# A change to a kernel

A Trainium2 kernel in raw Bass. Each change is traced through the code before it is run; then its result is given, and at the end why.

## The inputs

From the reference program:

~~~python
D_MODEL = 2048
BATCH = 1
SEQ = 256
DEPTH = 2
DEC_BATCH = 8
DEC_SEQ = 1
PAST_LEN = 2048
PAGE_SIZE = 128
N_A_LAYERS = DEPTH // 2
N_B_LAYERS = DEPTH - N_A_LAYERS
RMS_EPS = 1e-6
D_POOL = D_MODEL
POOL_WINDOWS = (2, 4, 8, 16)
N_POOL_GROUPS = len(POOL_WINDOWS)
POOL_GROUP_DIM = D_POOL // N_POOL_GROUPS
POOL_STATE = max(POOL_WINDOWS) - 1
HEAD_DIM = 128
DIL_PATTERNS = ((128, 1), (512, 4), (2048, 16))
N_DIL_GROUPS = len(DIL_PATTERNS)
HEADS_PER_GROUP = D_MODEL // 256
N_KV_HEADS = HEADS_PER_GROUP // 2
KV_DIM = N_KV_HEADS * HEAD_DIM
DIL_BLOCK = 128
MAX_WINDOW = max(w for w, _ in DIL_PATTERNS)
N_MEM = 256
MEM_HEADS = 4
MEM_HEAD_DIM = 128
MEM_DIM = MEM_HEADS * MEM_HEAD_DIM
D_FF = -(-8 * D_MODEL // (3 * 256)) * 256
kernel_name = 'yoco_pool_dilated_mem_decoder_step'
~~~

The reference program's inputs, by name, type and shape:

~~~text
x_prompt: float32 [1, 256, 2048]
x_sample: float32 [8, 1, 2048]
mem_prompt: float32 [1, 256, 2048]
state_pool: float32 [1, 8, 15, 2048]
cache_win_k: float32 [8, 2048, 4, 128]
cache_win_v: float32 [8, 2048, 4, 128]
cache_mem_k: float32 [2, 8, 256, 4, 128]
cache_mem_v: float32 [2, 8, 256, 4, 128]
norm_mix: float32 [2, 2048]
norm_mem_q: float32 [2, 2048]
norm_mem_kv: float32 [2, 2048]
norm_ffn: float32 [2, 2048]
pool_w_in: float32 [1, 2048, 2048]
pool_w_group: float32 [1, 4, 512, 512]
pool_scale: float32 [1, 2048]
pool_w_out: float32 [1, 2048, 2048]
norm_kv: float32 [2048]
w_k_shared: float32 [2048, 512]
w_v_shared: float32 [2048, 512]
dil_w_q: float32 [1, 2048, 3072]
dil_w_o: float32 [1, 1024, 2048]
mem_w_q: float32 [2, 2048, 512]
mem_w_k: float32 [2, 2048, 512]
mem_w_v: float32 [2, 2048, 512]
mem_w_o: float32 [2, 512, 2048]
ffn_w_gate: float32 [2, 2048, 5632]
ffn_w_up: float32 [2, 2048, 5632]
ffn_w_down: float32 [2, 5632, 2048]
norm_final: float32 [2048]
~~~

## The kernel

This version passes the check below. Parts that the changes do not touch are left out, as marked.

~~~python
from contextlib import ExitStack
import numpy as np
import concourse.bass as bass
from concourse import mybir
F32 = mybir.dt.float32
F32R = mybir.dt.float32r
ALU = mybir.AluOpType
ACT = mybir.ActivationFunctionType
AX = mybir.AxisListType
P = 128
D = 2048
DC = D // P
TP = 256
TS = 8
T = TP + TS
# ... lines 16 to 29 left out
BLK = 2048
# ... lines 31 to 46 left out
N0, G0 = {}, {}
# ... lines 48 to 53 left out
TURN0, _t = {}, 0
for _name, _nb, _ni in PHASES:
    if _nb == 0:
        TURN0[_name] = _t
        _t += _ni
CACHED = [(("mem", 0), 7), (("mem", 1), 8), (("x", 0), 11), (("x", 1), 12), (("x", 2), 13), (("state", 0), 14)]
# ... lines 60 to 71 left out
GEN = {"memkv0": 0, "mix0": 1, "memq0": 2, "ffn0": 3, "kv": 4, "mix1": 5, "memq1": 6, "ffn1": 7}
# ... lines 73 to 78 left out
XHI = {"memkv0": 0, "mix0": 1}
# ... lines 80 to 82 left out
STAT = {"mem": 1, "mix0": 2, "memq0": 3, "ffn0": 4, "kv": 5, "memq1": 6, "ffn1": 7, "final": 8}
def trunk(nc, a, o):
    (y_p, y_s, pool_p, pool_s, wk_p, wv_p, k_s, v_s, mem_k_p, mem_v_p) = o
    ctx = ExitStack()
    with ctx:
        def sb(name, shape, dt=F32):
            return ctx.enter_context(nc.sbuf_tensor(name, shape, dt))
        def sem(name):
            return ctx.enter_context(nc.semaphore(name))
        with nc.sbuf_tensor("whi", [P, NSPLIT, BLK], F32R) as whi:
            pass
        whi_flat = sb("whi_flat", [P, NSPLIT, BLK])
        with nc.sbuf_tensor("wlo", [P, NSPLIT, BLK], F32R) as wlo:
            pass
        raw = sb("raw", [P, NSPLIT, BLK])
        kx = sb("kx", [P, 2 * BLK])
        x = sb("x", [P, DC, T])
        with nc.sbuf_tensor("xs", [P, DC, 2, T], F32R) as xs:
            pass
        xs_flat = sb("xs_flat", [P, DC * 2 * T])
# ... lines 103 to 107 left out
        att = sb("att", [P, 16 * T])
# ... lines 109 to 115 left out
        ones = sb("ones", [P, P])
        gains = sb("gains", [P, 176])
        R = sb("R", [P, T])
# ... lines 119 to 122 left out
        ssqc = sb("ssqc", [P, 6])
        memT = kx[:, :].rearrange("p (m t) -> p m t", m=DC)
        tmp = sb("tmp", [P, 2360])
        qd = att[:, 0:12 * T].rearrange("p (a g h t) -> p a g h t", a=2, g=NG, h=2)
        qm = att[:, 0:4 * T].rearrange("p (h t) -> p h t", h=NH_MEM)
        def KTb(b):
            home, at = ((att, 0), (kx, 0), (kx, 1548), (att, 1548))[b] if b < 4 else (xs_flat, (b - 4) * 1548)
            return home[:, at:at + 1548].rearrange("p (k j) -> p k j", k=12)
        def shared_rows(kind, b):
            late = (N0["do"] + 2) % NSPLIT, (N0["do"] + 3) % NSPLIT
            if kind == "dk":
                if b in (1, 2):
                    return kx[:, (b - 1) * 1548 + 12:b * 1548]
                return whi_flat[:, late[0], 0:1536] if b == 3 else xs_flat[:, (b - 4) * 1548 + 12:(b - 3) * 1548]
            if b < 3:
                return (raw[:, late[0], 0:1536], whi_flat[:, late[1], 0:1536], raw[:, late[1], 0:1536])[b]
            return xs_flat[:, 4 * 1548:4 * 1548 + 1536] if b == 3 else KTb(b - 4).rearrange("p k j -> p (k j)")[:, 0:1536]
        def KTm(b):
            home, at = ((kx, 0), (att, 4 * T), (kx, BLK), (hA_flat, 8 * T))[b // 2]
            return home[:, at + (b % 2) * 1024:at + (b % 2 + 1) * 1024].rearrange("p (h j) -> p h j", h=NH_MEM)
        QzD = att[:, 3168:3936].rearrange("p (g b k h) -> p g b k h", g=NG, b=TS, k=KVH)
        QzM = att[:, 3936:4064].rearrange("p (b h c) -> p b h c", b=TS, h=NH_MEM)
# ... lines 145 to 152 left out
        us2 = tmp[:, 2216:2232].rearrange("p (m b) -> p m b", m=2)
        invc = tmp[:, 2232:2296].rearrange("p (g t) -> p g t", g=4)
        stage = att[:, 0:1024]
        stage2 = att[:, 1024:2048]
        stage_m = tmp[:, 0:1024]
# ... lines 158 to 163 stand in the diff
            return (kx[:, 3096:3864], xs_flat[:, 7744:8128]) if h == NH - 1 else (S[:, 0:768], S[:, 768:1152])
        Pn = tmp[:, 1152:1536]
        PT = tmp[:, 1552:1936]
        Pm = tmp[:, 0:1024].rearrange("p (a q j) -> p a q j", a=2, q=2)
        PTm = tmp[:, 1024:1536].rearrange("p (k t) -> p k t", k=2)
# ... lines 169 to 180 left out
        acc = ctx.enter_context(nc.psum_tensor("acc", [P, 4, 512], F32))
        ab = ctx.enter_context(nc.psum_tensor("ab", [P, 4, 512], F32))
        ident_in, gains_in, mask_in = sem("ident_in"), sem("gains_in"), sem("mask_in")
        raw_in = [[sem(f"raw_in{i}_{half}") for half in range(2)] for i in range(NSPLIT)]
        hi_ready, lo_ready = sem("hi_ready"), sem("lo_ready")
        half_used = sem("half_used")
        turned = sem("turned")
        acc_free = sem("acc_free")
# ... lines 189 to 195 left out
        xhi_ready, rows_summed, diag_ready = sem("xhi_ready"), sem("rows_summed"), sem("diag_ready")
        silu_ready = sem("silu_ready")
        zeros_ready = sem("zeros_ready")
# ... lines 199 to 228 left out
        def weight_source(n):
            name = [p for p, nb, _ in PHASES if nb and N0[p] <= n][-1]
# ... lines 231 to 264 left out
        def cached(key, j=0):
            s = CACHED_SLOT[key]
            if key[0] == "mem":
                return hA_flat[:, key[1] * BLK:(key[1] + 1) * BLK]
            if key == ("x", 0):
                return tmp[:, 0:BLK]
            if key == ("x", 1):
                return kv_flat[:, 0:BLK]
            if key == ("x", 2):
                return mKT[0:2 * TS, 0, :, :].rearrange("p h t -> p (h t)")
            if key[0] == "state":
                return (mKT[:, 1, :, :], mV[:, 1, :, :])[j].rearrange("p c k -> p (c k)")
            if key[0][0] == "m":
                home, at = {5: (hA_flat, 8 * T), 9: (kv_flat, 0), 10: (kx, BLK)}.get(s, (xs_flat, s * BLK))
                return home[:, at:at + BLK]
            if key == ("dk", 0):
                return (mKT[:, 0, 0:2, :], mKT[:, 0, 2:4, :])[j].rearrange("p h t -> p (h t)") if j < 2 else mV[:, 0, 0, :]
            return shared_rows(*key)[:, j * MEMD:(j + 1) * MEMD]
        def load_cached(eng, key):
            kind, i = key
            done = cached_in[CACHED_SLOT[key]]
            if kind == "mem":
                eng.dma_start(cached(key), a["mem_prompt"][0, i * P:(i + 1) * P, :]).then_inc(done, 16)
            elif key == ("x", 0):
                eng.dma_start(cached(key), a["x_prompt"][0, 0:P, :]).then_inc(done, 16)
            elif key == ("x", 1):
                eng.dma_start(cached(key), a["x_prompt"][0, P:2 * P, :]).then_inc(done, 16)
            elif kind == "x":
                eng.dma_start(cached(key), a["x_sample"][:, 0, :].rearrange("b (h c) -> (b h) c", h=2)).then_inc(done, 16)
            elif kind == "state":
                rows = a["state_pool"][0].rearrange("b t c -> (b t) c")
                for j in range(2):
                    eng.dma_start(cached(key, j)[0:TS * NST, :], rows[:, 1024 * j:1024 * (j + 1)]).then_inc(done, 16)
# ... lines 298 to 301 left out
            else:
                src = a["cache_win_k" if kind == "dk" else "cache_win_v"][i].rearrange("t h d -> t (h d)")
                for g, d in enumerate(DILS):
                    rows = src[PAST - WIN_KEYS * d:PAST, :].rearrange("(p q) c -> p q c", q=d)[:, 0, :]
                    eng.dma_start(cached(key, g), rows).then_inc(done, 16)
        def cached_landed(eng, key):
            eng.wait_ge(cached_in[CACHED_SLOT[key]], CACHED_LAND[key])
        def landed(eng, n, half, more=0):
# ... lines 310 to 326 left out
        def _(eng):
# ... lines 328 to 392 left out
        def _(eng):
# ... lines 394 to 405 left out
            def root(k, width=T, cols=0):
                eng.wait_ge(stat_ready, k)
                if width:
                    last = nc.scalar.activation(std[:, 0:width], ab[:, 3, 0:width], ACT.Sqrt, bias=eps[:, :], scale=1.0 / D)
# ... lines 410 to 421 left out
            def side_copy(k, out):
                eng.wait_ge(side_turned, k + 1)
                rows, width = out.shape
                nc.scalar.copy(out, ab[0:rows, 0:2, :].rearrange("p b c -> p (b c)")[:, 0:width]).then_inc(side_free, 1)
            def copy_item(g, out, in_):
                eng.wait_ge(acc_free, g)
                nc.scalar.copy(out, in_).then_inc(acc_free, 1)
            def gain_column(gen, m):
                return GAIN["kv"][0] + m if gen == "kv" else GAIN[gen[:-1]][int(gen[-1])] + m
            def squares(gen, j, g):
                q = SQ0[gen]
                eng.wait_ge(acc_free, g + 1)
                if j > 1 or j and q:
                    eng.wait_ge(sq_added, 7 * q + j - 1)
                nc.scalar.activation((sq if j else ssq)[:, :, :], x[:, 2 * j:2 * j + 2, :], ACT.Square).then_inc(sq_ready, 1)
            def high_tiles(gen, m0, g=None):
                if g is not None:
                    eng.wait_ge(acc_free, g + 1)
                for m in (m0, m0 + 1):
                    c = gain_column(gen, m)
                    nc.scalar.activation(xs[:, m, 0, :], x[:, m, :], ACT.Copy, scale=gains[:, c:c + 1]).then_inc(xs_high, 1)
# ... lines 443 to 451 left out
            def memory_keys_turned(l, b):
                eng.wait_ge(kt_ready, KT0[f"m{l}"] + b + 1)
                src = ab[:, 0:2, :] if b < 4 else acc[:, 2 * (G0[f"mq{l}"] % 2):2 * (G0[f"mq{l}"] % 2) + 2, :]
                nc.scalar.copy(KTm(b).rearrange("p h j -> p (h j)"), src.rearrange("p b c -> p (b c)")).then_inc(kt_free, 1)
            def memory_queries(l):
# ... lines 457 to 460 left out
                root(STAT[f"memq{l}"])
# ... lines 462 to 464 left out
            def mem_attention(l):
# ... lines 466 to 471 left out
                def samples_exp(q):
                    softmax_exp([(PsM[:, q, :], acc[:, sc + q, 0:TP], 16 + q, 20 + q)])
# ... lines 474 to 485 left out
            def ffn(l):
                for part in range(3):
                    n, g, turns = N0[f"f{l}g{part}"], G0[f"f{l}g{part}"], PARTS[part] // 2
                    def turn(i):
                        hi(n + 2, 4 * i)
                        if part == 0 and isinstance(i, int):
                            root(STAT[f"ffn{l}"])
                            nc.scalar.preload_act_table(ACT.Silu)
                        hi(n + 3, 4 * i)
                        eng.wait_ge(acc_free, 2 * i + (g + 1))
# ... lines 496 to 505 left out
                        with eng.Fori(0, 4) as i:
                            for j in range(4):
                                hi(nd + 2 + j, 4 * i)
                        at[0] = nd + 18
                    else:
# ... lines 511 to 519 stand in the diff
                eng.wait_ge(rows_summed, 2 + 2 * c + half)
                nc.scalar.activation(ab[:, 2:4, :].rearrange("p b c -> p (b c)"),
                                     cached(("x", c))[:, half * 1024:(half + 1) * 1024], ACT.Square,
                                     accum_out=ssqc[:, 2 + 2 * half + c:3 + 2 * half + c]).then_inc(rows_summed, 1)
            def high_x(gen, m, src, width):
                c = GAIN[gen[:-1]][0 if gen == "memkv0" else int(gen[-1])] + m
                return nc.scalar.activation(xs[:, m, 0, 0:width], src, ACT.Copy, scale=gains[:, c:c + 1]).then_inc(xhi_ready, 1)
            eng.dma_start(ident[:, :], a["c_ident"]).then_inc(ident_in, 16)
            for j, name in enumerate(("norm_mem_kv", "norm_mix", "norm_mem_q", "norm_ffn")):
                eng.dma_start(gain_rows[32 * j:32 * (j + 1), 0:P], a[name].rearrange("l (m p) -> (l m) p", p=P)).then_inc(gains_in, 16)
            for j, name in enumerate(("norm_kv", "norm_final")):
# ... lines 531 to 545 stand in the diff
                if m % 4 == 3 and m < 12:
                    upto(1 + m // 4)
            eng.dma_start(mask[:, :, :], a["c_mask"]).then_inc(mask_in, 16)
            eng.dma_start(invc, a["c_inv"]).then_inc(mask_in, 16)
            root(STAT["mem"], TP)
            eng.wait_ge(rows_summed, 2)
            nc.scalar.activation(stdc[:, 0:2], ssqc[:, 0:2], ACT.Sqrt, bias=eps[:, :], scale=1.0 / D).then_inc(std_ready, 1)
            for m in range(DC):
                c = GAIN["memkv"][1] + m
                nc.scalar.activation((hA, hB)[m // 8][:, m % 8, 0, 0:TP], memT[:, m, :], ACT.Copy,
                                     scale=gains[:, c:c + 1]).then_inc(high_ready, 1)
            upto(N0["memk0"] + 1)
            eng.wait_ge(std_ready, STAT["mem"] + 1)
# ... lines 559 to 569 left out
            root(STAT["mix0"])
            upto(N0["grp"] + 1)
            for gi in range(4):
                upto(N0["grp"] + gi + 2)
                for j in range(2):
                    g = G0["grp"] + 2 * gi + j
                    eng.wait_ge(half_used, 2 * (N0["grp"] + gi) + 1 + j)
                    eng.wait_ge(acc_free, g)
                    for m in range(2):
                        c = GAIN["scale"][0] + 4 * gi + 2 * j + m
                        last = nc.scalar.activation(zF[:, 2 * gi + j, m, :], acc[:, 2 * (g % 2) + m, 0:T], ACT.Copy, scale=gains[:, c:c + 1])
                    last.then_inc(acc_free, 1)
# ... lines 582 to 593 left out
            root(STAT["kv"])
# ... lines 595 to 616 left out
            def dil_keys(b):
                if b in (0, 3):
                    eng.wait_ge(s_ready, NH_MEM + (NH - 2 if b == 0 else NH))
                for part in range(2):
                    g = gk + 2 * b + part
                    eng.wait_ge(turned, TURN0["dk"] + 2 * b + part + 1)
# ... lines 623 to 625 left out
                    copy_item(g, KTb(b)[:, 6 * part:6 * part + 6, 0:P],
                              acc[:, 2 * (g % 2):2 * (g % 2) + 2, :].rearrange("p b (s c) -> p (b s) c", c=P)[:, 0:6, :])
# ... lines 628 to 652 left out
            root(STAT["final"], 0, 3)
            for k in range(1, 6, 2):
                eng.wait_ge(turned, TURN0["y"] + k + 1)
# ... lines 656 to 660 left out
        def _(eng):
            mm = nc.tensor.matmul
# ... lines 663 to 666 left out
            def item_free(g, more=0):
                if g >= 2:
                    eng.wait_ge(acc_free, more + (g - 1))
            def products(out, s, col, tile, first, last):
                hi_, lo_ = tile
                w_hi, w_lo = whi[:, s, col:col + P], wlo[:, s, col:col + P]
                mm(out, w_hi, hi_, start=first, stop=False)
                mm(out, w_hi, lo_, start=False, stop=False)
                return mm(out, w_lo, hi_, start=False, stop=last)
            def xtile(k, width=T):
                return xs[:, k, 0, 0:width], xs[:, k, 1, 0:width]
            def htile(k, width=T):
                h, k = (hA, k) if k < 8 else (hB, k - 8)
                return h[:, k, 0, 0:width], h[:, k, 1, 0:width]
            def xs_wait(gen):
                return lambda k: eng.wait_ge(xs_ready, 16 * GEN[gen] + k + 1)
            def h_wait(base):
                return lambda k: eng.wait_ge(h_ready, base + k // 2 + 1) if k % 2 == 0 else None
            def pair_item(n, g, nb, tile, ready=None, nmore=0, gmore=0, width=T, after_first=None, halves=None):
                item_free(g, gmore)
                for i in range(nb):
                    for k in range(8):
                        if k % 4 == 0:
                            block_ready(n + i, k // 4, nmore)
                        if ready is not None:
                            ready(8 * i + k)
                        for m in range(2):
                            last = products(acc[:, 2 * (g % 2) + m, 0:width], (n + i) % NSPLIT, k * 256 + m * P,
                                            tile(8 * i + k, width), i == k == 0, i == nb - 1 and k == 7)
# ... lines 696 to 701 left out
            def pair_phase(name, items, nb, tile, ready=None, width=T, after_first=None):
                for j in range(items):
                    pair_item(N0[name] + nb * j, G0[name] + j, nb, tile, ready if j == 0 else None, width=width,
                              after_first=after_first if j == 0 else None)
            def pair_loop(name, turns, items, tile, ready=None):
                with eng.Fori(0, turns) as i:
                    for j in range(items):
                        pair_item(N0[name] + 2 * j, G0[name] + j, 2, tile, ready if j == 0 else None,
                                  nmore=2 * items * i, gmore=items * i)
            def quad_item(n, g, nb, tile, ready, after_first=None):
                for i in range(nb):
                    block_ready(n + i, 1)
                    for m in range(4):
                        if i == 0 and m % 2 == 0:
                            item_free(g + m // 2)
                        for k in range(4):
                            if m == 0 and ready is not None:
                                ready(4 * i + k)
                            last = products(acc[:, 2 * ((g + m // 2) % 2) + m % 2, 0:T], (n + i) % NSPLIT,
# ... lines 721 to 727 stand in the diff
                    s = (n + i) % NSPLIT
                    for k in range(4):
                        if k % 2 == 0:
                            eng.wait_ge(hi_ready, 2 * (n + i) + k // 2 + 1)
                        if ready is not None:
                            ready(4 * i + k)
                        w_hi = whi[:, s, k * 512:(k + 1) * 512]
                        for c in range(2):
                            x_hi, x_lo = (part[:, c * P:(c + 1) * P] for part in (tile or xtile)(4 * i + k))
                            mm(acc[:, 2 * (g % 2) + c, :], x_hi, w_hi, start=i == k == 0, stop=False)
                            mm(acc[:, 2 * (g % 2) + c, :], x_lo, w_hi, start=False, stop=False)
                    for k in range(4):
                        if k % 2 == 0:
                            eng.wait_ge(lo_ready, 2 * (n + i) + k // 2 + 1)
                        w_lo = wlo[:, s, k * 512:(k + 1) * 512]
                        for c in range(2):
                            x_hi = (tile or xtile)(4 * i + k)[0][:, c * P:(c + 1) * P]
# ... lines 745 to 751 stand in the diff
                    eng.wait_ge(side_free, k)
                for rows, j, n, src in parts:
                    last = nc.tensor.transpose(ab[0:rows, j // 4, (j % 4) * P:(j % 4) * P + n],
                                               src, ident[0:src.shape[0], 0:src.shape[0]])
                last.then_inc(side_turned, 1)
            def turn_item(g, parts):
                item_free(g)
                for rows, j, n, src in parts:
                    last = nc.tensor.transpose(acc[0:rows, 2 * (g % 2) + j // 4, (j % 4) * P:(j % 4) * P + n],
                                               src, ident[0:src.shape[0], 0:src.shape[0]])
                last.then_inc(turned, 1)
            def row_statistics(k, d, samples):
                eng.wait_ge(diag_ready, d)
                for c in range(2):
                    last = mm(ab[:, 3, c * P:(c + 1) * P], ones[:, :], sq_flat[:, c * P:(c + 1) * P], start=True, stop=True)
                if samples:
                    last = mm(ab[:, 3, TP:T], ones[:, :], ssq[:, 0, 0:TS], start=True, stop=True)
                last.then_inc(stat_ready, 1)
            def statistics(k):
                eng.wait_ge(sq_added, 7 * (k - 2))
                for m in range(2):
                    last = mm(ab[:, 3, 0:T], ones[:, :], ssq[:, m, :], start=m == 0, stop=m == 1)
                last.then_inc(stat_ready, 1)
            def final_statistics(of, first):
                for c in range(3):
                    tn = P if c < 2 else TS
                    for m in range(2):
                        last = mm(ab[0:tn, 3, 300 + c:301 + c], of[:, m, c * P:c * P + tn], ones[:, 0:1],
                                  start=first and c == m == 0, stop=not first and m == 1, skip_group_check=True)
                return last
            def mem_attention(l):
# ... lines 783 to 785 left out
                def scores(h):
                    eng.wait_ge(acc_free, g + h // 2 + 1)
# ... lines 788 to 791 left out
                    for q in range(2):
                        last = mm(ab[:, h % 2, q * TP:(q + 1) * TP], qm[:, h, q * P:(q + 1) * P], mKT[:, l, h, :],
# ... lines 794 to 802 left out
                def weigh(h):
# ... lines 804 to 806 left out
                    out = acc[:, vo + 1, 0:TP] if h % 2 else ab[:, 3, 0:TP]
                    for k in range(2):
                        last = mm(out, mV[:, l, k, h * P:(h + 1) * P], PTm[:, k, :], start=k == 0, stop=k == 1)
                    last.then_inc(o_ready, 1)
                def turn_keys(b):
                    key = (f"mk{l}", b // 2)
                    cached_landed(eng, key)
                    if b == 4:
                        eng.wait_ge(acc_free, g + 1)
                    elif b:
                        eng.wait_ge(kt_free, k0 + b)
                    rows = cached(key).rearrange("p (b k c) -> p b k c", b=2, k=2)
                    for h in range(NH_MEM):
                        for k in range(2):
                            j = 2 * h + k
                            dst = (ab[:, j // 4] if b < 4 else acc[:, sc + j // 4])[:, (j % 4) * P:(j % 4 + 1) * P]
                            last = nc.tensor.transpose(dst, rows[:, b % 2, k, h * P:(h + 1) * P], ident[:, :])
                    last.then_inc(kt_ready, 1)
                def sample_scores(q):
                    eng.wait_ge(qz_ready, l + 1)
                    eng.wait_ge(kt_free, k0 + TS)
                    for h in range(NH_MEM):
                        for b in range(4 * q, 4 * q + 4):
                            r = 32 * (b % 4)
                            last = mm(acc[r:r + NH_MEM, sc + q, 0:TP], QzM[:, b, h, :], KTm(b)[:, h, :],
# ... lines 832 to 839 left out
                def sample_values(q, between=None):
                    following(eng, pt_ready)
                    for i in range(2 * q, 2 * q + 2):
                        cached_landed(eng, (f"mv{l}", i))
                    for k in range(2):
                        for h in range(NH_MEM):
                            for b in range(4 * q, 4 * q + 4):
                                rows = cached((f"mv{l}", b // 2)).rearrange("p (b k c) -> p b k c", b=2, k=2)
                                r = 32 * (b % 4)
                                last = mm(acc[r:r + NH_MEM, vo + q, 0:P], PTzM[:, k, b, h, :],
# ... lines 850 to 857 left out
                pair_item(n, g, 2, xtile, xs_wait(f"memq{l}"), after_first=lambda: statistics(STAT[f"memq{l}"]),
# ... lines 859 to 880 left out
            def dil_scores(h):
                a_, hh, kv = (h // 2) % 2, h % 2, h // 2
                eng.wait_ge(acc_free, G0["dq"] + 3 * (h // 2) + 3)
# ... lines 884 to 887 left out
                for g in range(NG):
                    mm(ab[:, g // 2, (g % 2) * TP:(g % 2 + 1) * TP], qd[:, a_, g, hh, P:TP], KT[:, kv, 0:TP],
                       start=True, stop=True)
                for g in range(NG):
                    last = mm(ab[:, 2, g * P:(g + 1) * P], qd[:, a_, g, hh, 0:P], KT[:, kv, 0:P], start=True, stop=True)
# ... lines 893 to 900 left out
            def dil_out(h):
                following(eng, pt_ready)
                v = slice((h // 2) * P, (h // 2 + 1) * P)
                mm(ab[:, 3, 0:TP], V[:, 0, v], PT[:, 0:TP], start=True, stop=False)
                mm(ab[:, 3, P:TP], V[:, 1, v], PT[:, TP:TP + P], start=False, stop=True).then_inc(o_ready, 1)
            gk = G0["dk"]
            def dil_turn_keys(b):
                cached_landed(eng, ("dk", b))
                for part in range(2):
                    turn_item(gk + 2 * b + part, [(P, i, P, cached(("dk", b), j // 4)[:, (j % 4) * P:(j % 4 + 1) * P])
                                                  for i, j in enumerate(range(6 * part, 6 * part + 6))])
            def dil_sample_scores(q):
                eng.wait_ge(acc_free, gk + 8 * q + 8)
                if q == 0:
                    eng.wait_ge(s_free, NH)
                for g in range(NG):
                    for kv in range(KVH):
                        for b in range(4 * q, 4 * q + 4):
                            r = 32 * (b % 4)
                            last = mm(ab[r:r + NH, q, g * 129:(g + 1) * 129], QzD[:, g, b, kv, :], KTb(b)[:, KVH * g + kv, :],
# ... lines 921 to 928 left out
            def dil_sample_values(q, between=None):
# ... lines 930 to 932 left out
                for g in range(NG):
                    for kv in range(KVH):
                        for b in range(4 * q, 4 * q + 4):
                            if g == kv == 0:
                                cached_landed(eng, ("dv", b))
                            r = 32 * (b % 4)
                            last = mm(ab[r:r + NH, (3, 0)[q], 0:P], PTzD[:, g, b, kv, :],
                                      cached(("dv", b), g)[:, kv * P:(kv + 1) * P], start=g == kv == 0,
# ... lines 941 to 945 left out
            def dil_turn_outputs(q):
                following(eng, os_ready)
                nc.tensor.transpose(acc[:, q, 0:P], Os[:, q, :], ident[:, :]).then_inc(t_ready, 1)
# ... lines 949 to 971 left out
            eng.wait_ge(ones_ready, 1)
            for i in range(12):
                mm(acc[:, 3, 0:P], ones[:, :], ones[:, :], start=True, stop=True)
            eng.wait_ge(ident_in, 16)
            eng.wait_ge(zeros_ready, 1)
# ... lines 977 to 988 stand in the diff
                                           for c in range(2) for h in range(NH_MEM)])
            def turn_x(i):
                c, j = divmod(i, 2)
                cached_landed(eng, ("x", c))
                side_turn(SIDE["xt"] + i, [(P, m, P, cached(("x", c))[:, (8 * j + m) * P:(8 * j + m + 1) * P]) for m in range(8)])
            def turn_x_samples():
                cached_landed(eng, ("x", 2))
                side_turn(SIDE["xs"], [(P, m, 2 * TS, cached(("x", 2))[:, m * P:(m + 1) * P]) for m in range(8)])
            def turn_state(j):
# ... lines 998 to 1004 stand in the diff
                      halves={0: lambda: turn_x(3), 1: lambda: turn_state(0), 2: lambda: turn_state(1)})
            value_phase("memv1", htile, lambda k: eng.wait_ge(low_ready, k + 1), lambda: turn_memory_keys(0))
            pair_phase("memk1", 2, 2, htile, width=TP)
            pair_item(N0["win"], G0["win"], 2, xtile, xs_wait("mix0"),
                      after_first=lambda: row_statistics(STAT["mix0"], 2, True), halves={0: lambda: turn_memory_keys(1)})
# ... lines 1010 to 1019 left out
            def ffn(l):
                for part in range(3):
                    g_, d_ = f"f{l}g{part}", f"f{l}d{part}"
                    turns = PARTS[part] // 2
                    if part == 0:
                        pair_item(N0[g_], G0[g_], 2, xtile, xs_wait(f"ffn{l}"), after_first=lambda: statistics(STAT[f"ffn{l}"]))
# ... lines 1026 to 1044 left out
            pair_phase("ksh", 2, 2, xtile, xs_wait("kv"), after_first=lambda: statistics(STAT["kv"]))
            def turn_shared(k, of, g):
                eng.wait_ge(acc_free, g + 2)
# ... lines 1048 to 1056 left out
            for hp in range(4):
                for g in range(NG):
                    n, gi = N0["dq"] + 6 * hp + 2 * g, G0["dq"] + 3 * hp + g
                    first = (lambda hp=hp, g=g: steps[2 * g](2 * hp - 2)) if hp else None
                    pair_item(n, gi, 2, xtile, xs_wait("mix1") if hp == g == 0 else None, after_first=first,
# ... lines 1062 to 1068 left out
            for k in range(6):
# ... lines 1070 to 1079 left out
                elif k == 3:
                    eng.wait_ge(std_ready, STAT["final"] + 1)
# ... lines 1082 to 1085 left out
                for m in range(8):
                    last = nc.tensor.transpose((ab if c == 1 else acc)[0:rows, at + m // 4, (m % 4) * P:(m % 4 + 1) * P],
                                               xg[:, 8 * j + m, t0:t0 + rows], ident[:, :])
                last.then_inc(turned, 1)
        @block.vector
        def _(eng):
# ... lines 1092 to 1105 left out
            def banks(g, width=T):
                return acc[:, 2 * (g % 2):2 * (g % 2) + 2, 0:width]
            def columns(g):
                return acc[:, 2 * (g % 2):2 * (g % 2) + 2, :].rearrange("p b (s c) -> p (b s) c", c=P)
            def twice(ap):
                return ap.rearrange("p (o t) -> p o t", o=1).to_broadcast([P, 2, ap.shape[1]])
            def rms(k, width=T, cols=0, signal=None):
                eng.wait_ge(std_ready, k + 1)
                if width:
                    v.reciprocal(R[:, 0:width], std[:, 0:width])
# ... lines 1116 to 1121 left out
                eng.drain()
            def split_x(gain, m0, width=T):
                def dst(m, part):
                    return xs[:, m, part, 0:width]
                for m in (m0, m0 + 1):
                    v.tensor_scalar(dst(m, 0), x[:, m, 0:width], gains[:, gain + m:gain + m + 1], None, ALU.mult)
                eng.drain()
                for m in (m0, m0 + 1):
                    v.scalar_tensor_tensor(out=dst(m, 1), in0=x[:, m, 0:width], scalar=gains[:, gain + m:gain + m + 1],
                                           in1=dst(m, 0).bitcast(F32), op0=ALU.mult, op1=ALU.subtract).then_inc(xs_ready, 1)
            def low_tiles(gen, m0):
                for m in (m0, m0 + 1):
                    c = GAIN["kv"][0] + m if gen == "kv" else GAIN[gen[:-1]][int(gen[-1])] + m
                    eng.wait_ge(xs_high, XS0[gen] + m + 1)
                    v.scalar_tensor_tensor(out=xs[:, m, 1, :], in0=x[:, m, :], scalar=gains[:, c:c + 1],
                                           in1=xs[:, m, 0, :].bitcast(F32), op0=ALU.mult, op1=ALU.subtract).then_inc(xs_ready, 1)
            def add_x(g, m0):
                dst = x[:, m0:m0 + 2, :]
                v.tensor_tensor(dst, banks(g), dst, ALU.add).then_inc(acc_free, 1)
            def final_tiles(m0):
                eng.drain()
                for m in (m0, m0 + 1):
                    c = GAIN["final"][0] + m
                    last = v.tensor_scalar(xg[:, m, :], x[:, m, :], gains[:, c:c + 1], None, ALU.mult)
                last.then_inc(y_ready, 1)
            def split_h(h, t, src, tn=2):
                v.tensor_copy(h[:, t, 0, :], src)
                eng.drain()
                v.tensor_tensor(h[:, t, 1, :], src, h[:, t, 0, :].bitcast(F32), ALU.subtract).then_inc(h_ready, 1)
            side = ab[:, 0:2, :].rearrange("p b c -> p (b c)")
            side_columns = ab[:, 0:2, :].rearrange("p b (s c) -> p (b s) c", c=P)
            v.memset(ones[:, :], 1.0).then_inc(ones_ready, 1)
            v.memset(eps[:, :], EPS)
            v.memset(ab[:, :, :], 0.0).then_inc(zeros_ready, 1)
            def memory_turned(g, c, j):
# ... lines 1157 to 1167 stand in the diff
                eng.wait_ge(xhi_ready, 16 * XHI[gen] + m + 1)
                v.scalar_tensor_tensor(out=xs[:, m, 1, 0:width], in0=src, scalar=gains[:, c:c + 1],
                                       in1=xs[:, m, 0, 0:width].bitcast(F32), op0=ALU.mult, op1=ALU.subtract).then_inc(xs_ready, 1)
            def low_memory(m):
                h, k, c = (hA, hB)[m // 8], m % 8, GAIN["memkv"][1] + m
                eng.wait_ge(high_ready, m + 1)
                v.scalar_tensor_tensor(out=h[:, k, 1, 0:TP], in0=memT[:, m, :], scalar=gains[:, c:c + 1],
                                       in1=h[:, k, 0, 0:TP].bitcast(F32), op0=ALU.mult, op1=ALU.subtract).then_inc(low_ready, 1)
            def diagonals(c0):
# ... lines 1177 to 1182 stand in the diff
                return last
            def memory_keys(l, j):
                block_used(N0[f"memk{l}"] + 2 * j + 1)
                g = G0[f"memk{l}"] + j
                v.tensor_tensor(mKT[:, l, 2 * j:2 * j + 2, :], banks(g, TP), twice(R[:, 0:TP]), ALU.mult).then_inc(acc_free, 1)
            def memory_values(l):
                g = G0[f"memv{l}"]
                block_used(N0[f"memv{l}"] + 3)
                for c in range(2):
                    last = v.tensor_scalar(mV[:, l, c, :], acc[:, 2 * (g % 2) + c, :], Rc[:, c:c + 1], None, ALU.mult)
                last.then_inc(acc_free, 1)
# ... lines 1194 to 1204 left out
            def state_turned(j):
                eng.wait_ge(side_turned, SIDE["st"] + j + 1)
                for q in range(2):
                    w = 2 << (2 * j + q)
                    rows = side_columns[:, 4 * q:4 * q + 4, 0:TS * NST].rearrange("p s (b t) -> p s b t", t=NST)
                    last = v.tensor_reduce(wsum[:, 8 * j + 4 * q:8 * j + 4 * q + 4, :], rows[:, :, :, NST - (w - 1):NST],
                                           AX.X, ALU.add)
                last.then_inc(side_free, 1)
# ... lines 1213 to 1222 stand in the diff
            upto(N0["memk0"])
            memory_values(0)
            x_samples_turned()
            upto(N0["memk0"] + 1)
            x_turned(0)
# ... lines 1228 to 1235 left out
            eng.wait_ge(stat_ready, STAT["mem"])
            diagonals(2)
            squares = sq_flat[:, TP:TP + P].rearrange("p (m b) -> p m b", b=TS)
            v.tensor_tensor(squares, x[:, :, TP:T], x[:, :, TP:T], ALU.mult)
            eng.drain()
            v.tensor_reduce(ssq[:, 0, 0:TS], squares.rearrange("p m b -> p b m"), AX.X, ALU.add).then_inc(diag_ready, 1)
# ... lines 1242 to 1263 left out
            eng.drain()
            for j in range(8):
                n, g = N0["win"] + 2 * j, G0["win"] + j
                upto(n + 2)
                if j == 0:
                    eng.wait_ge(mask_in, 32)
                    rms(STAT["mix0"])
# ... lines 1271 to 1277 left out
                v.tensor_tensor(U[:, :, 16:UP], b[:, :, 0:TP], twice(R[:, 0:TP]), ALU.mult)
                v.tensor_tensor(usm, b[:, :, TP:T], twice(R[:, TP:T]), ALU.mult).then_inc(acc_free, 1)
                eng.drain()
# ... lines 1281 to 1283 left out
                for i in range(gi + 1):
                    dst, first = (Ta, Tb)[i % 2], 2 * step - 1
                    v.tensor_tensor(dst[:, :, first:UP], src[:, :, first:UP], src[:, :, first - step:UP - step], ALU.add)
                    eng.drain()
                    src, step = dst, 2 * step
                for m in range(2):
                    v.tensor_tensor(src[:, m, 16:32], src[:, m, 16:32], invc[:, gi, :], ALU.mult)
                v.tensor_tensor(us2, usm, wsum[:, 2 * j:2 * j + 2, :], ALU.add)
                eng.drain()
                pooled = (Tb if src is Ta else Ta)[:, :, 0:T]
                v.scalar_tensor_tensor(out=pooled[:, :, 0:TP], in0=src[:, :, 16:UP], scalar=1.0 / w, in1=U[:, :, 16:UP],
                                       op0=ALU.mult, op1=ALU.subtract)
                v.scalar_tensor_tensor(out=pooled[:, :, TP:T], in0=us2, scalar=1.0 / w, in1=usm, op0=ALU.mult, op1=ALU.subtract)
                eng.drain()
                split_h(hA if j < 4 else hB, slice(2 * j % 8, 2 * j % 8 + 2), pooled)
                eng.drain()
            for gi in range(4):
                upto(N0["grp"] + gi + 2)
                for j in range(2):
                    block_used(N0["grp"] + gi)
                    eng.wait_ge(acc_free, G0["grp"] + 2 * gi + j + 1)
                    h, t = (hA, 4 * gi + 2 * j) if gi < 2 else (hB, 4 * gi + 2 * j - 8)
                    split_h(h, slice(t, t + 2), zF[:, 2 * gi + j])
            eng.drain()
# ... lines 1308 to 1320 left out
            def maxima(parts):
                for in_, c, ax in parts:
                    v.tensor_reduce(small[:, c + 8:c + 9], in_, ax, ALU.max)
                eng.drain()
                for i, (_, c, _) in enumerate(parts):
                    last = v.tensor_scalar(small[:, c:c + 1], small[:, c + 8:c + 9], -SCALE, None, ALU.mult)
                    if i == len(parts) - 1:
                        last.then_inc(nb_ready, 1)
            def inverses(c, n=2):
                following(eng, e_ready)
                v.reciprocal(small[:, c + 12:c + 12 + n], small[:, c + 4:c + 4 + n])
                eng.drain()
            def head_out(h, src):
                v.tensor_copy(hA[:, h, 0, 0:TP], src)
                eng.drain()
                v.tensor_tensor(hA[:, h, 1, 0:TP], src, hA[:, h, 0, 0:TP].bitcast(F32), ALU.subtract).then_inc(h_ready, 1)
            def samples_out(bank, heads, q):
# ... lines 1338 to 1340 left out
                eng.drain()
                return v.tensor_tensor(dst[1], src, dst[0].bitcast(F32), ALU.subtract)
            def mem_attention(l):
# ... lines 1344 to 1346 left out
                def queries(j):
                    block_used(n + 2 * j + 1)
                    v.tensor_tensor(qm[:, 2 * j:2 * j + 2, :], banks(g + j), twice(R[:, :]), ALU.mult).then_inc(acc_free, 1)
# ... lines 1350 to 1367 left out
                def samples_probabilities(q):
                    inverses(16 + q, 1)
                    v.tensor_scalar(PsM[:, q, :], PsM[:, q, :], small[:, 28 + q:29 + q], None, ALU.mult).then_inc(p_ready, 1)
# ... lines 1371 to 1377 left out
                def samples_rows(q):
                    eng.wait_ge(v_used, VU0[f"m{l}"] + 4 * q + 4)
                    v.tensor_copy(Os[:, q, :], acc[:, 2 * ((g + 1) % 2) + q, 0:P]).then_inc(os_ready, 1)
# ... lines 1381 to 1396 left out
                eng.drain()
# ... lines 1398 to 1435 left out
            def ffn(l, gen):
                for part in range(3):
                    n, g, turns = N0[f"f{l}g{part}"], G0[f"f{l}g{part}"], PARTS[part] // 2
                    e0 = 22 * l + sum(PARTS[:part]) // 2
                    def turn(i, h, t):
# ... lines 1441 to 1446 left out
                        v.tensor_tensor(gateF, banks(g), twice(R[:, :]), ALU.mult).then_inc(acc_free, 1)
# ... lines 1448 to 1451 left out
                        eng.drain()
                        block_used(n + 3, 4 * i)
                        v.tensor_tensor(upF, banks(g + 1), siluF, ALU.mult).then_inc(acc_free, 1)
                        eng.drain()
                        split_h(h, t, upF)
                        eng.drain()
# ... lines 1458 to 1466 left out
                    if part < 2:
                        nd, gd = N0[f"f{l}d{part}"], G0[f"f{l}d{part}"]
                        with eng.Fori(0, 4) as i:
                            for j in range(2):
# ... lines 1471 to 1474 left out
                                v.tensor_tensor(dst, banks(gd + j), dst, ALU.add).then_inc(acc_free, 1)
                        eng.drain()
# ... lines 1477 to 1494 left out
            for j in range(2):
# ... lines 1496 to 1500 left out
                v.tensor_tensor(KT[:, 2 * j:2 * j + 2, :], banks(G0["ksh"] + j), twice(R[:, :]), ALU.mult).then_inc(acc_free, 1)
            v.memset(Vrep, 0.0)
            for j in range(2):
# ... lines 1504 to 1511 left out
                v.tensor_tensor(VT[:, 2 * j:2 * j + 2, :], banks(G0["vsh"] + j), twice(R[:, :]), ALU.mult).then_inc(acc_free, 1)
# ... lines 1513 to 1518 left out
            eng.drain()
            def dil_masked(h):
# ... lines 1521 to 1525 left out
                v.tensor_tensor(S0, ab[:, 2, 0:384].rearrange("p (g j) -> p g j", g=NG), mask[:, :, P:2 * P], ALU.add).then_inc(s_free, 1)
                eng.drain()
# ... lines 1528 to 1531 left out
            def dil_probabilities(h):
# ... lines 1533 to 1535 left out
                for (src, w, o_) in ((upper, TP, 0), (lower, P, TP)):
                    v.tensor_tensor(Pn[:, o_:o_ + w], src[:, 0:w], src[:, w:2 * w], ALU.add)
                eng.drain()
                for (src, w, o_) in ((upper, TP, 0), (lower, P, TP)):
                    v.tensor_tensor(Pn[:, o_:o_ + w], Pn[:, o_:o_ + w], src[:, 2 * w:3 * w], ALU.add)
                eng.drain()
                for i, (w, o_) in enumerate(((TP, 0), (P, TP))):
                    last = v.tensor_scalar(Pn[:, o_:o_ + w], Pn[:, o_:o_ + w], small[:, 12 + d + i:13 + d + i], None, ALU.mult)
# ... lines 1544 to 1552 left out
            for hp in range(4):
                for j in range(6):
                    n, g = N0["dq"] + 6 * hp + j, G0["dq"] + 3 * hp + j // 2
                    upto(n + 2)
                    if j % 2:
                        block_used(n)
                        dst = qd[:, hp % 2, j // 2]
                        v.tensor_tensor(dst, banks(g), twice(R[:, :]), ALU.mult).then_inc(acc_free, 1)
                        eng.drain()
# ... lines 1562 to 1564 left out
            def dil_samples_max(q):
                eng.wait_ge(scored, SC0["dil"] + 4 * q + 4)
                maxima([(ab[:, q, 0:387], 16 + q, AX.X)])
            def dil_samples_probabilities(q):
                inverses(16 + q, 1)
                v.tensor_scalar(PsDf[:, q, :], PsDf[:, q, :], small[:, 28 + q:29 + q], None, ALU.mult).then_inc(p_ready, 1)
                eng.drain()
                v.tensor_reduce(small[:, 8 + q:9 + q], PsD[:, q, :, P], AX.X, ALU.add)
# ... lines 1573 to 1579 left out
            def dil_samples_rows(q):
                eng.wait_ge(v_used, VU0["dil"] + 4 * q + 4)
                v.scalar_tensor_tensor(out=Os[:, q, :], in0=Vrep[:, q, :], scalar=small[:, 8 + q:9 + q],
                                       in1=ab[:, (3, 0)[q], 0:P], op0=ALU.mult, op1=ALU.add).then_inc(os_ready, 1)
# ... lines 1584 to 1593 left out
            eng.drain()
# ... lines 1595 to 1604 left out
            samples_out(acc[:, 0, 0:P], NH, 0)
            dil_samples_rows(1)
            following(eng, t_ready)
            samples_out(acc[:, 1, 0:P], NH, 1).then_inc(h_ready, 1)
            eng.drain()
# ... lines 1610 to 1619 left out
            rms(STAT["final"], 0, 3, rms_ready)
            for k in range(0, 6, 2):
                eng.wait_ge(turned, TURN0["y"] + k + 1)
                rows, dst, src, r = output_item(k)
                v.tensor_scalar(dst, src, r, None, ALU.mult).then_inc(y_out[0], 1)
        @block.gpsimd
        def _(eng):
            gp = nc.gpsimd
            def add_squares(gen):
                q = SQ0[gen]
                for j in range(1, 7 if gen == "final" else 8):
                    eng.wait_ge(sq_ready, 8 * q + j + 1)
                    gp.tensor_tensor(ssq[:, :, :], ssq[:, :, :], sq[:, :, :], ALU.add).then_inc(sq_added, 1)
                    eng.drain()
            def taken(g):
                eng.wait_ge(acc_free, g + 1)
# ... lines 1636 to 1642 left out
                    load_cached(eng, (f"mv{l}", i))
            def load_first_keys(l):
                if l == 0:
                    eng.wait_ge(stored[0], STORED[2])
                    eng.wait_ge(stored[1], STORED[3])
                else:
# ... lines 1649 to 1654 stand in the diff
                          stage_u.rearrange("p (c k) -> p c k", c=2)).then_inc(stored[0], 16)
            eng.wait_ge(side_free, SIDE["mk"] + 2)
            eng.dma_start(mem_v_p[1, 0].rearrange("(c p) h d -> p c (h d)", p=P), mV[:, 1, :, :]).then_inc(out_done, 16)
            eng.dma_start(mem_k_p[1, 0].rearrange("(c p) h d -> p c (h d)", p=P),
                          stage2.rearrange("p (c k) -> p c k", c=2)).then_inc(stored[1], 16)
            for j in range(2):
# ... lines 1661 to 1690 left out
            for key in (("dk", 3), ("dv", 0)):
                load_cached(eng, key)
            eng.wait_ge(half_used, 2 * N0["do"])
            for key in [("dk", b) for b in range(4, TS)] + [("dv", b) for b in range(1, 4)]:
                load_cached(eng, key)
# ... lines 1696 to 1735 left out
~~~

## The check

Each version is built for the chip and then run in the instruction-level simulator with its race detector on. The run must end, and the outputs must be finite and agree with the reference within bounds. A version can fail by a data race, a semaphore race, a deadlock, NaN or inf, wrong values, a read of memory that it has not written, or a refusal by the build. The simulator fills memory that was never written with NaN and refuses most reads of bytes that still belong to an earlier tile.

## Change 1, to the kernel above

~~~diff
--- before.py
+++ after.py
@@ -158,6 +158,7 @@
         stage_u = kv_flat[:, 0:1024]
         zF = xs_flat[:, 0:16 * T].rearrange("p (j m t) -> p j m t", j=8, m=2)
         gain_rows = att[:, 2048:2304]
+        squared = xs_flat[:, 6400:8448]
         VT = att[:, 2048:2048 + 4 * T].rearrange("p (h t) -> p h t", h=KVH)
         S = tmp[:, 0:1152]
         def scores_of(h):
@@ -511,9 +512,7 @@
                         at[0] = n + 4 * turns + 2
             def rows_sum(key, c):
                 cached_landed(eng, key)
-                if c:
-                    eng.wait_ge(rows_summed, c)
-                nc.scalar.activation(ab[:, :, :].rearrange("p b c -> p (b c)"), cached(key), ACT.Square,
+                nc.scalar.activation(att[:, 0:BLK], cached(key), ACT.Square,
                                      accum_out=ssqc[:, c:c + 1]).then_inc(rows_summed, 1)
             def x_rows_sum(c, half):
                 cached_landed(eng, ("x", c))
@@ -531,15 +530,20 @@
                 eng.dma_start(gain_rows[16 * j:16 * (j + 1), P:2 * P], a[name].rearrange("(m p) -> m p", p=P)).then_inc(gains_in, 16)
             eng.dma_start(gain_rows[32:48, P:2 * P], a["pool_scale"].rearrange("l (m p) -> (l m) p", p=P)).then_inc(gains_in, 16)
             nc.scalar.preload_act_table(ACT.Copy)
-            eng.wait_ge(zeros_ready, 1)
-            for c in range(2):
-                rows_sum(("mem", c), c)
+            rows_sum(("mem", 0), 0)
+            eng.wait_ge(turned, TURN0["memload0"] + 2)
+            copy_item(G0["memload0"] + 1, memT[:, 8:16, 0:P],
+                      acc[:, 2:4, :].rearrange("p b (s c) -> p (b s) c", c=P))
             at[0] = 1
             hi_half(0, 0)
+            eng.wait_ge(turned, TURN0["xload"] + 1)
+            copy_item(G0["xload"], gains[:, :], acc[:, 2 * (G0["xload"] % 2), 0:176])
             eng.wait_ge(acc_free, G0["xload"] + 1)
             for m in range(DC):
                 if m == 8:
                     eng.wait_ge(acc_free, G0["memload2"] + 1)
+                if m == 12:
+                    eng.wait_ge(rows_summed, 2)
                 high_x("memkv0", m, memT[:, m, :], TP)
                 if m == 1:
                     hi_half(0, 1)
@@ -721,7 +725,7 @@
                                             k * 512 + m * P, tile(4 * i + k), i == k == 0, i == nb - 1 and k == 3)
                         if m % 2 == 1:
                             last.then_inc(half_used, 1)
-            def value_phase(name, tile, ready, after):
+            def value_phase(name, tile, ready, after, after_block=0):
                 n, g = N0[name], G0[name]
                 item_free(g)
                 for i in range(4):
@@ -745,7 +749,7 @@
                             last = mm(acc[:, 2 * (g % 2) + c, :], x_hi, w_lo, start=False, stop=i == 3 and k == 3)
                         if k % 2 == 1:
                             last.then_inc(half_used, 1)
-                    if i == 0:
+                    if i == after_block:
                         after()
             def side_turn(k, parts):
                 if k:
@@ -977,12 +981,18 @@
             def turn_memory(g, c, j):
                 cached_landed(eng, ("mem", c))
                 turn_item(g, [(P, m, P, cached(("mem", c))[:, (8 * j + m) * P:(8 * j + m + 1) * P]) for m in range(8)])
+            def keep_busy(n):
+                for _ in range(n):
+                    mm(ab[:, 3, 0:P], ones[:, :], ones[:, :], start=True, stop=True)
             turn_memory(G0["memload0"], 0, 0)
             turn_memory(G0["memload0"] + 1, 0, 1)
+            keep_busy(3)
             turn_memory(G0["memload1"], 1, 0)
             eng.wait_ge(gains_in, GAINS_IN)
             turn_item(G0["xload"], [(P, 0, P, gain_rows[:, 0:P]), (P, 1, 48, gain_rows[0:48, P:2 * P])])
+            keep_busy(5)
             turn_memory(G0["memload2"], 1, 1)
+            keep_busy(1)
             def turn_memory_keys(l):
                 eng.wait_ge(acc_free, G0[f"memk{l}"] + 2)
                 side_turn(SIDE["mk"] + l, [(P, 4 * c + h, P, mKT[:, l, h, c * P:(c + 1) * P])
@@ -998,7 +1008,8 @@
                 cached_landed(eng, ("state", 0))
                 side_turn(SIDE["st"] + j, [(P, m, TS * NST, cached(("state", 0), j)[0:TS * NST, m * P:(m + 1) * P])
                                            for m in range(8)])
-            value_phase("memv0", None, xs_wait("memkv0"), lambda: row_statistics(STAT["mem"], 1, False))
+            value_phase("memv0", None, xs_wait("memkv0"), lambda: row_statistics(STAT["mem"], 1, False),
+                        after_block=1)
             pair_item(N0["memk0"], G0["memk0"], 2, xtile, width=TP,
                       halves={0: lambda: turn_x_samples(), 1: lambda: turn_x(0), 2: lambda: turn_x(1), 3: lambda: turn_x(2)})
             pair_item(N0["memk0"] + 2, G0["memk0"] + 1, 2, xtile, width=TP,
@@ -1157,11 +1168,8 @@
                 eng.wait_ge(turned, g + 1)
                 v.tensor_copy(memT[:, 8 * j:8 * j + 8, c * P:(c + 1) * P], columns(g)).then_inc(acc_free, 1)
             memory_turned(G0["memload0"], 0, 0)
-            memory_turned(G0["memload0"] + 1, 0, 1)
+            eng.wait_ge(acc_free, G0["memload0"] + 2)
             memory_turned(G0["memload1"], 1, 0)
-            eng.wait_ge(turned, TURN0["xload"] + 1)
-            v.tensor_copy(gains[:, :], acc[:, 2 * (G0["xload"] % 2), 0:176]).then_inc(acc_free, 1)
-            memory_turned(G0["memload2"], 1, 1)
             eng.drain()
             def low_x(gen, m, src, width):
                 c = GAIN[gen[:-1]][0 if gen == "memkv0" else int(gen[-1])] + m
@@ -1177,6 +1185,9 @@
                 eng.wait_ge(rows_summed, 6 if c0 else 2)
                 if c0:
                     v.tensor_tensor(ssqc[:, 2:4], ssqc[:, 2:4], ssqc[:, 4:6], ALU.add)
+                    eng.drain()
+                else:
+                    v.tensor_reduce(ssqc[:, 1:2], squared[:, 0:256], AX.X, ALU.add)
                     eng.drain()
                 for c in range(2):
                     last = v.tensor_scalar(sq_flat[:, c * P:(c + 1) * P], ident[:, :], ssqc[:, c0 + c:c0 + c + 1], None, ALU.mult)
@@ -1213,10 +1224,13 @@
             eng.wait_ge(ident_in, 16)
             for m in range(DC):
                 low_x("memkv0", m, memT[:, m, :], TP)
-                if m == 1:
-                    diagonals(0).then_inc(diag_ready, 1)
                 if m % 4 == 3:
                     upto(m // 4)
+                if m == 3:
+                    memory_turned(G0["memload2"], 1, 1)
+                    eng.drain()
+                if m == 7:
+                    diagonals(0).then_inc(diag_ready, 1)
             rms(STAT["mem"], TP, 2)
             for m in range(6):
                 low_memory(m)
@@ -1649,6 +1663,14 @@
                     eng.wait_ge(half_used, 2 * N0["do"] + 1)
                 for i in range(2):
                     load_cached(eng, (f"mk{l}", i))
+            cached_landed(eng, ("mem", 1))
+            gp.tensor_tensor(squared, cached(("mem", 1)), cached(("mem", 1)), ALU.mult)
+            eng.drain()
+            for width in (1024, 512, 256):
+                last = gp.tensor_tensor(squared[:, 0:width], squared[:, 0:width], squared[:, width:2 * width], ALU.add)
+                if width > 256:
+                    eng.drain()
+            last.then_inc(rows_summed, 1)
             eng.wait_ge(side_free, SIDE["mk"] + 1)
             eng.dma_start(mem_v_p[0, 0].rearrange("(c p) h d -> p c (h d)", p=P), mV[:, 0, :, :]).then_inc(out_done, 16)
             eng.dma_start(mem_k_p[0, 0].rearrange("(c p) h d -> p c (h d)", p=P),
~~~

### Trace

1. Hunks in order.
- `squared = xs_flat[:, 6400:8448]`: a new name inside the bytes of `xs`.
- `rows_sum`: the throw-away output moves from `ab` to `att[:, 0:BLK]`, and its self-wait goes.
- ACT start: `zeros_ready` wait removed, one `rows_sum`, copies of memload0+1 and xload taken over, new wait `rows_summed, 2` before m = 12.
- `value_phase`: new `after_block`, 1 for memv0.
- PE: `keep_busy` into `ab[:, 3, 0:P]`.
- DVE: two copies removed, a wait on `acc_free` added, memload2 moved behind m = 3, `diagonals(0)` moved behind m = 7 with a `tensor_reduce` of `squared[:, 0:256]`.
- Pool: square of mem row block 1 into `squared`, three folding adds, one `rows_summed`.

2. ACT scratch. `att[:, 0:2048]` against `gain_rows = att[:, 2048:2304]`: disjoint, so the gain DMAs issued just before do not meet it. `stage` and `stage2` share `att` 0 to 2048, but their writers are in left-out lines, long after. The single early `rows_sum` needs no wait on itself. Closed.

3. Does dropping `zeros_ready` on ACT matter? ACT no longer writes `ab` at the start. PE still has `eng.wait_ge(zeros_ready, 1)` before the turns, and `keep_busy` stands after that. The matmul output is 128 fp32 columns of one bank with start and stop, and no one reads it before `row_statistics` rewrites bank 3 from the same queue with start=True. Closed.

4. `acc_free` order, items 0 to 4 (memload0, memload0+1, memload1, xload, memload2, as the PE order of turns suggests). Item 0: DVE, value 1. Item 1: ACT `copy_item` waits `acc_free` ≥ 1, makes 2. DVE waits `G0["memload0"] + 2` = 2, copies item 2, makes 3. ACT's xload copy waits 3, makes 4.

Can memload2 increment before xload? PE's `item_free(4)` asks only for 3, so `turned` may reach 5 early. DVE's memload2 copy, however, stands after `low_x` m = 3, which waits `xhi_ready` for tile 3. ACT issues `high_x` only past `eng.wait_ge(acc_free, G0["xload"] + 1)`, which is 4. The increment to 5 therefore follows the one to 4. No semaphore race here.

5. Banks and data of the moved copies. Item 1 is in `acc[:, 2:4]`, item 3 in bank 2, as the old `columns(g)` had it. ACT writes `memT[:, 8:16, 0:P]`, DVE writes columns P to 2P of the same tiles at memload2. ACT's m = 8 waits `acc_free` memload2+1, so both halves are present; DVE's reads of those tiles follow `xhi_ready`. Deadlock at m = 8? DVE reaches memload2 after tiles 0 to 3, which ACT has already issued; its `upto(0)` needs only the first weight block. No cycle in the printed lines.

6. Pool fold. Widths 1024, 512, 256: 2048 squares become 256 sums in `squared[:, 0:256]`, with `eng.drain()` between dependent steps. Every partition stays with its own core, all operands are SBUF, fp32. The last add increments `rows_summed`. ACT gives one increment and Pool gives one, so 2 needs both and no ambiguity arises. `cached(("mem", 1))` is `hA_flat[:, 2048:4096]`, landed by `cached_landed`; the later ACT writes to `hA` come after its `rows_summed` wait. Closed.

7. Who else uses the bytes of `squared`? `xs` is [P, 16, 2, 264]; tile m begins at 528·m. Tile 11 ends at 6336. Tile 12 covers 6336 to 6864, its high part for width 256 covers 6336 to 6592. So `squared` (6400 on) lies in tiles 12 to 15. ACT's guard is `if m == 12: eng.wait_ge(rows_summed, 2)`, which orders its writes after Pool's last add.

8. Does that guard also cover the DVE reader? `diagonals(0)` waits `rows_summed` ≥ 2, then runs `v.tensor_reduce(ssqc[:, 1:2], squared[:, 0:256], AX.X, ALU.add)`, which reads 6400 to 6656. ACT's `high_x("memkv0", 12, ...)` writes 6336 to 6592. The overlap is 6400 to 6592, 192 columns on all partitions. Both sides are released by the same value 2 of the same semaphore, and neither waits for the other through it.

9. Is there an indirect order? Among ACT's waits between its start and m = 12:
- `acc_free` memload2+1 at m = 8. DVE gives that at m = 3 of its loop, before `low_x` 4 to 7 and before `diagonals(0)`.
- `upto(1)`, `upto(2)`, `upto(3)` after m = 3, 7, 11. Their bodies are left out. Anything they need from PE is at most use of an earlier weight block. Even use of block 1 requires from DVE `xs` tiles 4 to 7 and the low halves of block 1, and DVE supplies both with `low_x(7)` and `upto(1)`, which stand before `diagonals(0)`. PE increments `half_used` for block 1 before `after()`, where it would wait on `diag_ready`.
- The first ACT wait that follows the diagonals is `root(STAT["mem"], TP)`, after the whole loop of 16 tiles.

DVE's side: `low_x` 8 onward stands after the diagonals, but ACT does not wait on `xs_ready` in this loop. So nothing printed puts the reduce before ACT's write.

10. Is the conflict real in time? ACT may stand at m = 12 and DVE at `diagonals(0)` when Pool's final add lands; both then start together. If the write wins, the mean square of the second memory row block is taken partly from `high_x` values. In either schedule the two accesses are unordered, which the race detector reports.

11. Remaining places. `ssqc[:, 1:2]` is written by DVE, drained, then used as scalar; ACT writes only column 0 early. ACT reads `ssqc[:, 0:2]` after `root`, past PE's wait on `diag_ready`. PE waits for `diag_ready` after block 1, and DVE gives it after m = 7 without needing block 2. No hang.

12. Weighing: build rules, counts and progress hold up. The one fault is the unordered DVE read of `squared[:, 0:256]` against the ACT write of `xs[:, 12, 0, 0:256]`. Wrong values would be only a possible consequence. The forecast is a data race in SBUF.

Verdict before the run: it fails with a data race (chance of passing: 8 in 100).

### Result

The version failed with a data race.

~~~text
RaceCondition: Single-core race (core 0)
READ(xs_flat) without proper synchronization with prior op WRITE(xs) which is Activation instruction #32, but this READ is only synchronized with Activation instructions through #23.
Prior Instruction I-1331 : ACT Activation wait:S[rows_summed]>=2 out=[dt.float32r@xs_set+6336:[[8448, 128], [1, 256]]] in=[dt.float32@kx_set+3072:[[4096, 128], [1, 256]], 0, dt.float32@gains_set+12:[[176, 128], [1, 1]], 0] func=ActivationFunctionType.Copy  update:S[xhi_ready]++1
Current Instruction I-13811 : DVE TensorReduce wait:S[rows_summed]>=2 out=[dt.float32@ssqc_set+1:[[6, 128], [1, 1]]] in=[dt.float32@xs_flat_set+6400:[[8448, 128], [1, 256]]] op=AluOpType.add axis=AxisListType.X 
~~~

## Trying a fix

Steps 8 to 10 found it: ACT I-1331 writes 256 columns from 6336, DVE TensorReduce I-13811 reads 256 from 6400, both released by rows_summed>=2. ACT must wait for the reader, and diag_ready, raised by diagonals(0) after a drain, already signals that.

~~~diff
--- before.py
+++ after.py
@@ -544,5 +544,5 @@
                     eng.wait_ge(acc_free, G0["memload2"] + 1)
                 if m == 12:
-                    eng.wait_ge(rows_summed, 2)
+                    eng.wait_ge(diag_ready, 1)
                 high_x("memkv0", m, memT[:, m, :], TP)
                 if m == 1:
~~~

diag_ready reaches 1 only after the reduce has drained, and DVE waited for rows_summed 2 first, so Pool's fold is covered too. The second increment follows low_x 12, which needs ACT past this wait. The new risk is a cycle: diagonals(0) needs tile 7 and upto(1), likely supplied by ACT before m = 12. A second hidden fault remains possible, but the printed lines show none. Chance of passing: 86 in 100.

The patched version passed the check.

The pass bears out the cause. The patch cures the fault: ACT's tiles 12 to 15 now follow the DVE reduce. It gives up their overlap with `diagonals(0)`, scalings included. "ACT must wait for the reader" is too strong: the last add could write `squared[:, 1784:2040]`, in tile 15's low part, with the reduce reading there. That progress holds through the left-out `upto` was a guess; the run ended, though not on a chip.

## Why change 1 failed

Two waits on one producer do not order the two waiters. The rule comes from the message and the code: a count of 2 in `rows_summed` tells ACT that Pool has finished, not that DVE has read the sums.

The base kernel had no `squared`; ACT summed both row blocks into `ssqc`.

A run on a chip could go wrong: the Trainium skill's architecture page calls unsynchronised engine access to the same memory a real hazard, and an early write would spoil the second row block's mean square. Not run.

The trace in hindsight. The forecast was right. Steps 7 to 10 decided it, and they hold. Step 9 relied on reasoning about the left-out bodies of `upto`; the message settles that they supply no order. Step 2 left the later writers of `stage` and `stage2` to left-out lines, and the item numbers 0 to 4 in step 4 were inferred from the order of turns; the patched version keeps both arrangements and ran clean in the simulator. No second fault showed.

To carry over. When a scratch buffer is overlaid on bytes that another engine will rewrite, check that the rewrite is ordered after every read of the scratch, directly or through other waits; a wait on the producer's semaphore, shared with that reader, does not order the two.
